# A change to a kernel

A Trainium2 kernel in raw Bass. Each change is traced through the code before it is run; then its result is given, and at the end why.

## The inputs

From the reference program:

~~~python
D_MODEL = 1024
BATCH = 1
SEQ = 512
DEPTH = 2
DEC_BATCH = 8
DEC_SEQ = 4
PAST_LEN = 2048
PAGE_SIZE = 128
N_MIXERS = 2
N_LRU_LAYERS = (DEPTH + 1) // 2
N_SWA_LAYERS = DEPTH // 2
D_RNN = D_MODEL
LRU_BLOCKS = 8
LRU_BLOCK = D_RNN // LRU_BLOCKS
CONV_W = 4
LRU_C = 8.0
N_HEADS = 16
HEAD_DIM = 64
N_KV_HEADS = 2
GROUP = N_HEADS // N_KV_HEADS
WINDOW = 128
BLK = WINDOW
QKV_DIM = (N_HEADS + 2 * N_KV_HEADS) * HEAD_DIM
D_FF = 4 * D_MODEL
ALPHA = (2.0 * DEPTH) ** 0.25
BETA = (8.0 * DEPTH) ** -0.25
LN_EPS = 1e-5
kernel_name = 'hybrid_rglru_swa_sink_decoder_step'
~~~

The reference program's inputs, by name, type and shape:

~~~text
x_prompt: float32 [1, 512, 1024]
x_sample: float32 [8, 4, 1024]
state_lru_h: float32 [1, 8, 1024]
state_lru_conv: float32 [1, 8, 3, 1024]
cache_swa_k: float32 [1, 8, 128, 2, 64]
cache_swa_v: float32 [1, 8, 128, 2, 64]
lru_w_x: float32 [1, 1024, 1024]
lru_b_x: float32 [1, 1024]
lru_w_y: float32 [1, 1024, 1024]
lru_b_y: float32 [1, 1024]
lru_conv_w: float32 [1, 4, 1024]
lru_conv_b: float32 [1, 1024]
lru_w_ga: float32 [1, 8, 128, 128]
lru_b_ga: float32 [1, 8, 128]
lru_w_gi: float32 [1, 8, 128, 128]
lru_b_gi: float32 [1, 8, 128]
lru_lam: float32 [1, 1024]
lru_w_out: float32 [1, 1024, 1024]
lru_b_out: float32 [1, 1024]
swa_w_qkv: float32 [1, 1024, 1280]
swa_b_qkv: float32 [1, 1280]
swa_sinks: float32 [1, 16]
swa_w_o: float32 [1, 1024, 1024]
swa_b_o: float32 [1, 1024]
mlp_w_up: float32 [2, 1024, 4096]
mlp_w_down: float32 [2, 4096, 1024]
ln1_g: float32 [2, 1024]
ln1_b: float32 [2, 1024]
ln2_g: float32 [2, 1024]
ln2_b: float32 [2, 1024]
~~~

## The kernel

This version passes the check below. Parts that the changes do not touch are left out, as marked.

~~~python
import numpy as np
import concourse.bass as bass
from concourse import mybir
from contextlib import ExitStack
F32 = mybir.dt.float32
F32R = mybir.dt.float32r
ALU = mybir.AluOpType
ACT = mybir.ActivationFunctionType
AX = mybir.AxisListType
D = 1024
SEQ, DEC_B, DEC_T = 512, 8, 4
NS = DEC_B * DEC_T
TOK = SEQ + NS
KT = D // 128
DFF = 4 * D
CHUNKS = DFF // 512
WIN = 128
NB = SEQ // WIN
NKV, GRP, HD = 2, 8, 64
# ... lines 20 to 22 left out
NEG = -1.0e30
HALF = [(0, 256), (256, TOK - 256)]
HW = TOK - 256
VEC = {}
# ... lines 27 to 33 left out
NVEC = _at
def step_width(T):
# ... lines 36 to 41 stand in the diff
def build(nc, xp_t, xs_t, vec, w_y, w_x, w_ga, w_gi, w_out, w_qkv, w_o, w_up, w_down,
          ck_t, cache_k, cache_v, y_t, small, k_p, v_p, k_s, v_s):
    ctx = ExitStack()
    with ctx:
        top = [nc.sbuf_base]
        def place(name, shape, dt, at=None):
            size = int(np.prod(shape[1:])) * 4
            if at is None:
                at = (top[0] + 31) // 32 * 32
                top[0] = at + size
            t = nc.alloc_sbuf_tensor_at(name, shape, dt, offset=at)
            t_at[name] = at
            return t
        t_at = {}
# ... lines 56 to 58 left out
        x_hi = place("x_hi", [128, KT, TOK], F32R)
        x_lo = place("x_lo", [128, KT, TOK], F32R)
        m_hi = place("m_hi", [128, KT, TOK], F32R)
        m_lo = place("m_lo", [128, KT, TOK], F32R)
        acc = place("acc", [128, KT, TOK], F32)
# ... lines 64 to 68 left out
        top[0] = t_at["gate_hi"] + 8 * HW * 4 + 4096
        ones = place("ones", [128, 128], F32)
# ... lines 71 to 77 stand in the diff
        xc_at = place("xc_even", [128, 2, HW], F32)
        th_g = place("th_g", [128, 2, HW], F32)
# ... lines 80 to 84 left out
        sqt = place("sqt", [128, 2, HW], F32, t_at["sq"])
# ... lines 86 to 110 left out
        v_t = place("v_t", [128, TOK], F32, t_at["m_lo"] + m_half)
        k_t = place("k_t", [128, TOK], F32, t_at["m_lo"] + m_half + 4 * TOK)
        v_tok = place("v_tok", [128, NB, 128], F32, t_at["m_lo"] + m_half + 8 * TOK)
        k_tok = place("k_tok", [128, 128], F32, t_at["m_lo"] + m_half + 8 * TOK + 2048)
# ... lines 115 to 125 stand in the diff
        def sem(name):
            return ctx.enter_context(nc.semaphore(name))
# ... lines 128 to 131 left out
        s_whi, s_wlo = sem("slab_hi_done"), sem("slab_lo_done")
        s_unit = sem("unit_done")
        s_evA, s_evV = sem("read_by_scalar"), sem("read_by_vector")
# ... lines 135 to 144 left out
        s_sqt, s_s1, s_s2 = sem("square_ready"), sem("sum_added"), sem("square_added")
        s_var, s_std = sem("variance_ready"), sem("deviation_ready")
        s_xhat, s_y, s_ylo, s_res = sem("normed"), sem("y_ready"), sem("y_lo_done"), sem("residual_done")
# ... lines 148 to 153 left out
        s_cache = sem("cache_loaded")
        s_tok = sem("token_major_transposed")
        s_tokc = sem("token_major_copied")
        s_sc, s_sm, s_max = sem("scores_done"), sem("scores_masked"), sem("max_ready")
        s_exp, s_den, s_nrm = sem("exp_done"), sem("denominators_ready"), sem("probs_normed")
        s_pt, s_pt_read = sem("probs_transposed"), sem("probs_t_copied")
        s_pv, s_ohi, s_olo = sem("values_done"), sem("mixed_hi"), sem("mixed_lo")
# ... lines 161 to 163 left out
        def psum(l, c, p, t):
            n = chunk_unit(l, c, {P1: 6, P6: 6, P7: 6, P4: 6, P5: 4, P3: 4, P2: 2}[p])
            return bank[:, (n + t) % BANKS, :]
        def V(name, a=0, n=1):
            at = VEC[name][0]
# ... lines 169 to 177 stand in the diff
                plan(("gate", s - 1), "AAAA")
            plan(("y", s), "AA")
# ... lines 180 to 187 stand in the diff
        def plan_mlp(l):
            plan(("ln", 2 * l, 1), "AV")
            plan(("first", l), "A" * 4 + "V" * 8 + "A" * 4 + "V" * 8)
            plan(("loop", l), ("AA-VAAAA-V-V---A" + "V" * 16) * (CHUNKS - 2))
# ... lines 192 to 209 left out
        def unit_of(name, L, h, m):
            if name == "down":
                return down_unit(L // 2, CHUNKS - 1, h, m)
            if h == 0:
                return mark[(name, L, 0)] + m
            return mark[(name, L, 1, 0)] + m if m < ahead(L) else mark[(name, L, 1, 1)] + m - ahead(L)
# ... lines 216 to 225 stand in the diff
            return sum(1 for r in reader[:n] if r == who)
        yv, xv, ov, qv, pv = (w.rearrange("(k p) c -> p k c", p=128) for w in (w_y, w_x, w_out, w_qkv, w_o))
# ... lines 228 to 231 left out
        job_at = {}
# ... lines 233 to 238 left out
        def arrive(k=1):
            st = turn[0] % STAGES
# ... lines 241 to 293 left out
        def frees(name, end, n=4):
            w = job_at[name][1]
            for k in range(n):
                free_at[w + k] = end
        for p in range(4):
            frees(("pair", p), mark[("y", 2 * p + 1)] + 2)
        for l in range(2):
            frees(("o", l, 0), unit_of("o", 2 * l, 1, 3) + 1)
            frees(("o", l, 1), unit_of("o", 2 * l, 1, 7) + 1)
            w0 = job_at[("mlp", l)][1]
            for c in range(CHUNKS):
                for k in range(4):
                    up_done = product_done(l, c, P4) if 0 < c < CHUNKS - 1 else up_unit(l, c, 1, 3) + 1
# ... lines 307 to 327 stand in the diff
                        src.rearrange("p (i q) -> p i q", i=2))
            return (dst[:, :, SEQ:TOK].rearrange("p i (b t) -> p b i t", t=DEC_T),
                    src.rearrange("p (b i t) -> p b i t", b=DEC_B, i=KT))
        @block.sync
        def _(sp):
            def put(st, src):
                n = int(np.prod(src.shape[1:]))
                dst = stage[:, st, 0:n]
                if len(src.shape) == 3:
                    dst = dst.rearrange("p (k c) -> p k c", k=src.shape[1])
                sp.dma_start(dst, src).then_inc(s_arrived[st], 16)
# ... lines 339 to 438 left out
        def _(act):
            A = nc.scalar.activation
            seq = [0]
            def ordered(ins):
                seq[0] += 1
                ins.then_inc(s_seqA, 1)
                return seq[0]
            def split(js):
                for j in js:
                    hi, _, raw = split_targets(j)
                    kind, w = jobs[j]
                    act.wait_ge(s_arrived[where[j][0]], where[j][1])
                    if kind == "w" and w >= SLOTS:
                        act.wait_ge(s_unit, free_at[w - SLOTS])
                    if kind == "g" and j >= 14:
                        act.wait_ge(s_unit, mark[("gate", 2 * ((j - 4) // 5) - 3)] + 4)
                    A(hi, raw, ACT.Copy).then_inc(s_whi, 1)
            def split_in(l, c, k, freed, i=0):
                j = split_no(l, c, k)
                hi, _, raw = split_targets(j)
# ... lines 459 to 462 left out
                act.wait_ge(s_unit, i * 32 + freed)
# ... lines 464 to 470 stand in the diff
                    if h == 0:
                        act.wait_ge(s_xa[k], 16)
                    elif k == 0:
# ... lines 474 to 581 left out
            def square(L, h, m):
                c0, n = HALF[h]
                pos = tile_pos(L, h, m)
# ... lines 585 to 591 stand in the diff
            act.wait_ge(s_evA, read_by(mark[("y", 7)] + 2, "A"))
            A(z[:, 1, :, :HW], z[:, 1, :, :HW], ACT.Gelu_apprx_tanh).then_inc(s_gelu, 1)
            square(0, 0, 2)
            square(0, 0, 3)
            chain_hi(7)
            def norm_stats(L, h):
                _, n = HALF[h]
# ... lines 599 to 605 left out
            def norm_apply(L, h, beside=lambda t: None):
                c0, n = HALF[h]
                idx = 2 * L + h
                for k in range(KT):
# ... lines 610 to 612 left out
                    if L < 3:
                        A(x_hi[:, k, c0:c0 + n], xhat, ACT.Identity, bias=b, scale=g)
                        A(xhat, xhat, ACT.Identity, bias=b, scale=g).then_inc(s_y, 1)
                    elif k % 2 == 0:
                        A(xhat, xhat, ACT.Identity, bias=b, scale=g).then_inc(s_yout[0], 1)
                    if k % 2:
                        beside(k // 2)
            def tiles(L, early, late):
                def beside(t):
# ... lines 622 to 628 stand in the diff
                    square(L, 1, m)
# ... lines 630 to 750 left out
            def qkv(g, h, ts=range(4)):
# ... lines 752 to 758 stand in the diff
                    else:
                        bq = dv[:, 4, i - 2:i - 1]
                        if h == 1:
                            ordered(A(q_s[:, :, i - 2, :], src[:, 256:n].rearrange("p (b t) -> p b t", t=DEC_T),
                                      ACT.Identity, bias=bq, scale=HD ** -0.5))
                        A(q_tile(i - 2)[:, c0:c0 + 256], src[:, 0:256], ACT.Identity, bias=bq, scale=HD ** -0.5)\
                            .then_inc(s_evA, 1)
            qj = [job_at[("qkv", g)][0] for g in range(3)]
            split([qj[1]])
            norm_stats(1, 1)
# ... lines 769 to 815 stand in the diff
            norm_apply(3, 1)
        @block.vector
        def _(dve):
            vt = nc.vector
            seq = [0]
            def ordered(ins):
                seq[0] += 1
                ins.then_inc(s_seqV, 1)
                dve.wait_ge(s_seqV, seq[0])
            def split(js):
                for j in js:
                    hi, lo, raw = split_targets(j)
                    dve.wait_ge(s_whi, j + 1)
                    vt.tensor_tensor(lo, raw, hi.bitcast(F32), ALU.subtract).then_inc(s_wlo, 1)
# ... lines 830 to 861 left out
            def token_sum_3(l, part):
                hi, lo = halves(0)
                if part == 0:
# ... lines 865 to 867 left out
                    vt.tensor_tensor(raw_a[:, :, 0:256], acc[:, 0:4, 256:512], hi, ALU.subtract).then_inc(s_seqV, 1)
                else:
                    dve.wait_ge(s_seqV, seq[0])
                    vt.tensor_tensor(raw_a[:, :, 0:256], raw_a[:, :, 0:256], lo, ALU.subtract).then_inc(s_ssum, 1)
            def token_sum_4(l):
                hi, lo = halves(4)
                dve.wait_ge(s_slo, 4 * l + 2)
                ordered(vt.tensor_tensor(raw_b[:, :, 0:256], hi, raw_b[:, :, 0:256], ALU.subtract))
                vt.tensor_tensor(raw_b[:, :, 0:256], raw_b[:, :, 0:256], lo, ALU.add).then_inc(s_ssum, 1)
            def token_lo(l, n, lo, hi, raw):
                dve.wait_ge(s_shi, 4 * l + n)
# ... lines 879 to 885 stand in the diff
                    dve.wait_ge(s_xhi, 4 * h + k + 1)
                    vt.tensor_tensor(x_lo[:, 2 * k:2 * k + 2, c0:c0 + n], acc[:, 2 * k:2 * k + 2, c0:c0 + n],
                                     x_hi[:, 2 * k:2 * k + 2, c0:c0 + n].bitcast(F32), ALU.subtract).then_inc(s_xlo, 1)
# ... lines 889 to 979 left out
            for s in range(8):
# ... lines 981 to 990 left out
                for k in range(CONV):
                    for t in range(2):
# ... lines 993 to 997 left out
                        else:
                            ins = vt.scalar_tensor_tensor(xp, u[:, t, k:k + 256], wk, xp, ALU.mult, ALU.add)
                        if h == 1:
# ... lines 1001 to 1005 left out
                            else:
                                ins = vt.scalar_tensor_tensor(xs, us[:, t, :, k:k + DEC_T], wk, xs, ALU.mult, ALU.add)
# ... lines 1008 to 1058 left out
            def norm_apply(L, h, after_low=lambda t: None, after_mult=lambda t: None, after_centre=lambda: None,
# ... lines 1060 to 1079 left out
                for t in range(4):
                    vt.tensor_tensor(pair(acc, t), pair(acc, t), wide(rstd), ALU.mult).then_inc(s_xhat, 1)
# ... lines 1082 to 1085 left out
            def add_tile(name, L, h, m):
                n0 = unit_of(name, L, h, m)
                tile_done(L, h, m, unit(n0), read_by(n0 + 1, "V"))
            def tiles(name, L, early, late):
                def beside(t):
# ... lines 1091 to 1097 stand in the diff
                for m in range(ahead(L)):
                    add_tile(name, L, 1, m)
# ... lines 1100 to 1281 left out
            qj = job_at[("qkv", 1)][0]
# ... lines 1283 to 1298 stand in the diff
                else:
                    mk = V("mask_rows", 0, 2 * w).rearrange("p (b c) -> p b c", b=2)
                    for v in range(2):
                        ins = vt.tensor_tensor(pr[:, 2 * v:2 * v + 2, :], src[:, 2 * v:2 * v + 2, :], mk, ALU.add)
                        if v == 0:
                            seq[0] += 1
# ... lines 1305 to 1338 stand in the diff
            norm_apply(3, 1)
        @block.gpsimd
        def _(pool):
            pt = nc.gpsimd
# ... lines 1343 to 1356 left out
            for s in range(8):
# ... lines 1358 to 1363 left out
                if s:
                    pool.wait_ge(s_unit, mark[("gate", s - 1)] + 4)
# ... lines 1366 to 1372 left out
            def add_square(L, h, m):
# ... lines 1374 to 1386 stand in the diff
                for k in range(KT):
                    a = acc[:, k, c0:c0 + n]
                    if L == 1:
                        pool.wait_ge(s_ylo, 8 * 3 + (k + 1 if h else 2))
                        pt.tensor_scalar(a, a, ALPHA, V("b_o", k), ALU.mult, ALU.add).then_inc(s_res, 1)
                    elif k % 2:
                        pool.wait_ge(s_xhat, 4 * idx + k // 2 + 1)
# ... lines 1394 to 1400 stand in the diff
            def mlp(l):
# ... lines 1402 to 1413 left out
            pool.dma_start(kc_t[:, :, :], ck_t).then_inc(s_cache, 16)
            pool.dma_start(vc[:, :, :], cache_v.rearrange("b s c -> s b c")).then_inc(s_cache, 16)
            pool.dma_start(k_s[:, 0:WIN - DEC_T, :], cache_k[:, DEC_T:WIN, :]).then_inc(s_kept, 16)
# ... lines 1417 to 1448 stand in the diff
                    mm(out, wh, xl, start=False, stop=False)
                    ins = mm(out, wl, xh, start=False, stop=(k == last))
                ins.then_inc(s_unit, 1)
# ... lines 1452 to 1457 left out
            def pair_unit(n, w0, t, h):
                free_bank(n)
                product(n, HALF[h][1], [(*slab(w0, k // 4, 256 * (k % 4) + 128 * t), *act_cols(x_hi, x_lo, k, h))
                                        for k in range(KT)])
            def quad_pieces(w0, t, h, hi=x_hi, lo=x_lo):
                return [(*slab(w0, k // 2, 512 * (k % 2) + 128 * t), *act_cols(hi, lo, k, h)) for k in range(KT)]
# ... lines 1464 to 1477 left out
            def norm_sums(L, h):
                _, n = HALF[h]
                n0 = mark[("ln", L, h)]
                pe.wait_ge(s_s1, tile_pos(L, h, 7) + 1)
                free_bank(n0)
                mm(bank[:, n0 % BANKS, :n], ones[:, :], sums[h][0][:, :n], start=True, stop=True).then_inc(s_unit, 1)
                pe.wait_ge(s_s2, tile_pos(L, h, 7) + 1)
                free_bank(n0 + 1)
                mm(bank[:, (n0 + 1) % BANKS, :n], ones[:, :], sums[h][1][:, :n], start=True, stop=True)\
                    .then_inc(s_unit, 1)
# ... lines 1488 to 1504 left out
            def group_by_half(n0, h, pieces_of, ready, middle=None, early=3):
                width = HALF[h][1]
                for t in range(4):
# ... lines 1508 to 1514 stand in the diff
                    if k == KT - 1:
                        ins.then_inc(s_unit, 1)
                for k in range(4):
                    for on in ready(k):
                        pe.wait_ge(*on)
                    for t in range(4):
                        step(t, k)
                    if middle and k == early:
                        middle()
                for t in range(4):
                    for k in range(4, KT):
                        if t == 0:
                            for on in ready(k):
                                pe.wait_ge(*on)
                        step(t, k)
# ... lines 1530 to 1567 left out
            def first_tiles(n0, j, pieces_of):
                def step(t, k):
                    one_step(n0, t, k, 0, pieces_of)
                for pair in ((0, 1), (2, 3)):
                    for t in pair:
                        free_bank(n0 + t)
                    for k in range(KT - 2):
                        pe.wait_ge(s_wlo, j + 1 + k // 2)
# ... lines 1576 to 1579 left out
                pe.wait_ge(s_wlo, j + 4)
                pe.wait_ge(s_plo, 7)
# ... lines 1582 to 1591 stand in the diff
                            n0 = unit_of("o", L, 0, m)
                            if m == 0:
                                first_tiles(n0, j, lambda t: quad_pieces(w0, t, 0, *src))
                            if m == 4:
# ... lines 1596 to 1617 stand in the diff
                for m in range(4):
                    down_bank(l, c, h, m, i)
                for k in range(4):
                    pe.wait_ge(s_hlo, i * 8 + (t0 + k + 1))
                    if h == 0 and 0 < c < CHUNKS - 1:
                        pe.wait_ge(s_wlo, i * SPLITS + (split_no(l, c, DOWN[k]) + 1))
                    elif h == 0:
                        pe.wait_ge(s_wlo, slabs_of(l, c) + 5 + k)
# ... lines 1626 to 1708 left out
            def mlp(l):
# ... lines 1710 to 1731 left out
                up(l, last, 1, w0, ts=(0,))
# ... lines 1733 to 1742 stand in the diff
                    w = step_width(T)
                    for v in range(2):
                        for e in range(2):
                            ins = mm(bank[:, b0 + v, 256 * e:256 * e + w],
# ... lines 1747 to 1752 stand in the diff
                                b = 4 * bq + j
                                out = bank[32 * j:32 * j + 32, b0 + v, 256 * bq:256 * bq + WIN + NS]
                                qs = q_s[HD * v:HD * v + HD, b, :, :]
                                mm(out[:, 0:WIN], qs, kc_t[HD * v:HD * v + HD, b, :], start=True, stop=True)
# ... lines 1757 to 1850 stand in the diff
           lru_w_x, lru_b_x, lru_w_y, lru_b_y, lru_conv_w, lru_conv_b,
# ... lines 1852 to 1873 left out
    rows = np.full((128, 2, WIN + NS), NEG, np.float32)
# ... lines 1875 to 1919 left out
~~~

## The check

Each version is built for the chip and then run in the instruction-level simulator with its race detector on. The run must end, and the outputs must be finite and agree with the reference within bounds. A version can fail by a data race, a semaphore race, a deadlock, NaN or inf, wrong values, a read of memory that it has not written, or a refusal by the build. The simulator fills memory that was never written with NaN and refuses most reads of bytes that still belong to an earlier tile.

## Change 1, to the kernel above

~~~diff
--- before.py
+++ after.py
@@ -36,6 +36,8 @@
     return WIN + NS if T == 16 else (WIN if T < 4 else 2 * WIN)
 def tile_pos(L, h, m):
     return 16 * L + 8 * h + m
+TILES = (0, 1, 2, 4, 5, 6, 3, 7, 8, 12, 9, 13, 10, 14, 11, 15, 16)
+PROBS = 3
 STAGES = 4
 SLOTS = 8
 BANKS = 8
@@ -71,7 +73,6 @@
         dv = place("dv", [128, 12, KT], F32)
         tiny = place("tiny", [128, 8, KT], F32)
         out_small = place("out_small", [128, KT, 9 * 4], F32)
-        scratch = (top[0] + 31) // 32 * 32
         z = place("z", [128, 2, 2, HW], F32)
         sq = place("sq", [128, 2, HW], F32)
         th_r = place("th_r", [128, 2, HW], F32)
@@ -115,11 +116,12 @@
         kv_new = place("kv_new", [NS, 2, 128], F32, t_at["m_lo"] + m_half + 8 * TOK + 2560)
         q_a = place("q_a", [128, 4, SEQ], F32, t_at["m_hi"])
         q_b = place("q_b", [128, 4, SEQ], F32, t_at["m_lo"])
-        probs = place("probs", [128, 4, 4, 256], F32, scratch)
+        probs = place("probs", [128, PROBS, 4, 256], F32, t_at["sq"])
+        sqt_late = place("sqt_late", [128, 2, HW], F32, t_at["z"] + 8 * HW)
         probs_t = place("probs_t", [128, 2, 2, 512], F32, t_at["gate_hi"])
         stat = place("stat", [128, 4, 8, 4], F32, t_at["xc_lo"])
         q_s = place("q_s", [128, DEC_B, KT, DEC_T], F32, t_at["xc_hi"])
-        assert scratch + 16384 <= top[0]
+        assert t_at["sq"] + PROBS * 4096 <= t_at["sum_b"]
         def q_tile(i):
             return (q_a if i < 4 else q_b)[:, i % 4, :]
         bank = ctx.enter_context(nc.psum_tensor("bank", [128, BANKS, 512], F32))
@@ -169,9 +171,16 @@
             return vecs[:, at + a:at + a + n]
         reader = []
         mark = {}
-        def plan(name, who):
+        special = {}
+        def plan(name, who, banks=()):
             mark[name] = len(reader)
+            for k, b in enumerate(banks):
+                special[len(reader) + k] = b
             reader.extend(who)
+        def bank_of(n):
+            return special[n] if n in special else n % BANKS
+        def used_before(n):
+            return max(k for k in range(n) if bank_of(k) == bank_of(n))
         for s in range(8):
             plan(("x", s), "AA")
             if s:
@@ -180,8 +189,8 @@
         plan(("gate", 7), "AAAA")
         def ahead(L):
             return 2 if L == 0 else 1
-        def plan_tiles(name, L):
-            plan((name, L, 0), "V" * 8)
+        def plan_tiles(name, L, banks=()):
+            plan((name, L, 0), "V" * 8, banks)
             plan((name, L, 1, 0), "V" * ahead(L))
             plan(("ln", L, 0), "AV")
             plan((name, L, 1, 1), "V" * (8 - ahead(L)))
@@ -216,10 +225,18 @@
         plan_tiles("o", 0)
         plan_mlp(0)
         plan(("ln", 1, 1), "AV")
-        for g, h in ((0, 0), (1, 0), (0, 1), (1, 1), (2, 0), (2, 1)):
-            plan(("qkv", g, h), "AAAA" if g < 2 else "AA")
-        mark["attention"] = len(reader)
-        plan_tiles("o", 2)
+        plan(("qkv", 0, 0), "AAAA")
+        plan(("qkv", 1, 0), "AAAA")
+        ab = [(mark[("qkv", 0, 0)] + k) % BANKS for k in range(BANKS)]
+        PV, FILL, SCORE, TRANS = (ab[0], ab[3]), ab[1:3], ab[4:6], ab[6:8]
+        plan(("qkv", 0, 1), "AAAA", ab[0:4])
+        plan(("qkv", 1, 1), "AA", FILL[0:2])
+        plan(("qkv", 2, 0), "AA", (PV[1], PV[1]))
+        plan(("qkv", 1, 1, 2), "AA", FILL[0:2])
+        plan(("qkv", 2, 1), "AA", FILL[0:2])
+        def qkv_unit(g, h, t):
+            return mark[("qkv", 1, 1, 2)] + t - 2 if (g, h) == (1, 1) and t >= 2 else mark[("qkv", g, h)] + t
+        plan_tiles("o", 2, [FILL[m % 2] for m in range(KT)])
         plan_mlp(1)
         plan(("ln", 3, 1), "AV")
         def read_by(n, who):
@@ -307,21 +324,25 @@
                     free_at[w0 + 8 * c + k] = up_done
                     free_at[w0 + 8 * c + 4 + k] = down_unit(l, c, 1, 7) + 1
         for g, n in enumerate((4, 4, 2)):
-            frees(("qkv", g), mark[("qkv", g, 1)] + n, n)
+            frees(("qkv", g), qkv_unit(g, 1, n - 1) + 1, n)
         def next_jobs(s):
             p, h = s // 2, s % 2
             j = (job_at[("pair", p + 1)] if p < 3 else job_at[("o", 0, 0)])[0]
             return range(j, j + 2) if h == 0 else range(j + 2, j + (5 if p < 3 else 4))
         def next_slabs(name):
             return range(job_at[name][0], job_at[name][0] + 4)
-        def score_bank(T):
-            return (mark["attention"] + 2 * (T % 2)) % BANKS
-        def trans_bank(kb):
-            return (mark["attention"] + 4 + kb) % BANKS
-        def pv_bank(T):
-            return (mark["attention"] + 6 + T % 2) % BANKS
-        def mixed(T, dst):
-            src = bank[:, pv_bank(T), 0:256]
+        def qk_units(T):
+            if T == 16:
+                return qkv_unit(2, 1, 1)
+            h, i = T // 8, 2 * (T % 4) + 3
+            return max(qkv_unit(0, h, 0), qkv_unit(i // 4, h, i % 4))
+        def w_o_slab(o):
+            return job_at[("o", 1, 0)][0] + o - 3 if 3 <= o < 11 else None
+        def mixed_now(o):
+            return () if o < 2 else (o - 1,) if o < 7 else (6, 7) if o == 7 else (o,)
+        def mixed(o, dst):
+            T = TILES[o]
+            src = bank[:, PV[o % 2], 0:256]
             if T < 16:
                 n, i = T // 4, 2 * (T % 4)
                 return (dst[:, i:i + 2, WIN * n:WIN * n + WIN],
@@ -464,7 +485,7 @@
                 A(hi, raw, ACT.Copy).then_inc(s_whi, 1)
             def unit(n):
                 act.wait_ge(s_unit, n + 1)
-                return bank[:, n % BANKS, :]
+                return bank[:, bank_of(n), :]
             def x_split(h, ks=range(4)):
                 c0, n = HALF[h]
                 for k in ks:
@@ -585,7 +606,7 @@
                 act.wait_ge(s_evV, read_by(unit_of("down" if L % 2 else "o", L, h, m) + 1, "V"))
                 if pos >= 2:
                     act.wait_ge(s_s2, pos - 1)
-                A(sqt[:, pos % 2, :n], acc[:, m, c0:c0 + n], ACT.Square).then_inc(s_sqt, 1)
+                A((sqt_late if L == 2 else sqt)[:, pos % 2, :n], acc[:, m, c0:c0 + n], ACT.Square).then_inc(s_sqt, 1)
             square(0, 0, 0)
             square(0, 0, 1)
             chain_root(7, last)
@@ -622,7 +643,7 @@
                     if t:
                         square(L, 1, 2 + t)
                         split(late[t - 1:t])
-                for m in range(4 if L == 0 else 0, KT):
+                for m in range(4 if L == 0 else KT, KT):
                     split(early[m:m + 1])
                     square(L, 0, m)
                 for m in range(ahead(L)):
@@ -752,7 +773,7 @@
                 c0, n = HALF[h]
                 for t in ts:
                     i = 4 * g + t
-                    src = unit(mark[("qkv", g, h)] + t)[:, :n]
+                    src = unit(qkv_unit(g, h, t))[:, :n]
                     if i < 2:
                         A((k_t if i == 0 else v_t)[:, c0:c0 + n], src, ACT.Identity, bias=V("b_qkv", i))\
                             .then_inc(s_evA, 1)
@@ -769,47 +790,61 @@
             split(range(qj[1] + 1, qj[1] + 4))
             qkv(0, 0)
             norm_apply(1, 1, lambda t: qkv(1, 0, [t]))
-            qkv(0, 1)
+            def exponentials(o):
+                w = step_width(TILES[o])
+                act.wait_ge(s_max, o + 1)
+                for e in range(4):
+                    pr = probs[:, o % PROBS, e, 0:w]
+                    ordered(A(pr, pr, ACT.Exp, bias=stat[:, o % 4, 1, e:e + 1], accum_out=stat[:, o % 4, 2, e:e + 1]))
+                A(stat[:, o % 4, 4, :], stat[:, o % 4, 3, :], ACT.Exp).then_inc(s_exp, 1)
+            def take_transposes(o):
+                act.wait_ge(s_pt, o + 1)
+                if o >= 2:
+                    act.wait_ge(s_pv, o - 1)
+                ins = A(probs_t[:, o % 2, 0, :], bank[:, TRANS[0], :], ACT.Copy)
+                if step_width(TILES[o]) > WIN:
+                    ordered(ins)
+                    rows = NS if TILES[o] == 16 else 128
+                    ins = A(probs_t[0:rows, o % 2, 1, :], bank[0:rows, TRANS[1], :], ACT.Copy)
+                ins.then_inc(s_pt_read, 1)
+            def take_mixed(o):
+                act.wait_ge(s_pv, o + 1)
+                dst, src = mixed(o, x_hi)
+                A(dst, src, ACT.Copy).then_inc(s_ohi, 1)
+            qkv(0, 1, [0])
+            exponentials(0)
+            qkv(0, 1, [1, 2, 3])
             split([qj[2], qj[2] + 1])
-            qkv(1, 1)
+            exponentials(1)
+            qkv(1, 1, [0])
+            exponentials(2)
+            qkv(1, 1, [1])
+            take_transposes(0)
+            qkv(2, 0, [0])
+            take_transposes(1)
+            exponentials(3)
             act.wait_ge(s_tok, 1)
-            A(v_tok[:, :, :], bank[:, score_bank(1), :].rearrange("p (n d) -> p n d", n=NB), ACT.Copy)\
+            A(v_tok[:, :, :], bank[:, FILL[0], :].rearrange("p (n d) -> p n d", n=NB), ACT.Copy).then_inc(s_tokc, 1)
+            act.wait_ge(s_tok, 2)
+            A(k_tok[:, :], bank[:, FILL[1], 0:128], ACT.Copy).then_inc(s_tokc, 1)
+            A(kv_new[:, :, :], bank[0:NS, FILL[1], 128:384].rearrange("p (n d) -> p n d", n=2), ACT.Copy)\
                 .then_inc(s_tokc, 1)
-            act.wait_ge(s_tok, 2)
-            A(k_tok[:, :], bank[:, score_bank(1) + 1, 0:128], ACT.Copy).then_inc(s_tokc, 1)
-            A(kv_new[:, :, :], bank[0:NS, score_bank(1) + 1, 128:384].rearrange("p (n d) -> p n d", n=2), ACT.Copy)\
-                .then_inc(s_tokc, 1)
-            oj = job_at[("o", 1, 0)][0]
-            def exponentials(T):
-                w = step_width(T)
-                act.wait_ge(s_max, T + 1)
-                for e in range(4):
-                    pr = probs[:, T % 4, e, 0:w]
-                    ordered(A(pr, pr, ACT.Exp, bias=stat[:, T % 4, 1, e:e + 1], accum_out=stat[:, T % 4, 2, e:e + 1]))
-                A(stat[:, T % 4, 4, :], stat[:, T % 4, 3, :], ACT.Exp).then_inc(s_exp, 1)
-            exponentials(0)
-            qkv(2, 0, range(2))
-            qkv(2, 1, range(2))
-            exponentials(1)
-            for it in range(17 + 2):
-                if it + 2 < 17:
-                    exponentials(it + 2)
-                if it < 17:
-                    act.wait_ge(s_pt, it + 1)
-                    if it >= 2:
-                        act.wait_ge(s_pv, it - 1)
-                    ins = A(probs_t[:, it % 2, 0, :], bank[:, trans_bank(0), :], ACT.Copy)
-                    if step_width(it) > WIN:
-                        ordered(ins)
-                        rows = NS if it == 16 else 128
-                        ins = A(probs_t[0:rows, it % 2, 1, :], bank[0:rows, trans_bank(1), :], ACT.Copy)
-                    ins.then_inc(s_pt_read, 1)
-                if it >= 2:
-                    act.wait_ge(s_pv, it - 1)
-                    dst, src = mixed(it - 2, x_hi)
-                    A(dst, src, ACT.Copy).then_inc(s_ohi, 1)
-                if it % 2 == 0 and it < 16:
-                    split([oj + it // 2])
+            qkv(2, 0, [1])
+            take_mixed(0)
+            for o in range(2, 17):
+                take_transposes(o)
+                if w_o_slab(o) is not None:
+                    split([w_o_slab(o)])
+                if o + 2 < 17:
+                    exponentials(o + 2)
+                if o in (2, 3):
+                    qkv(1, 1, [o])
+                elif o in (5, 6):
+                    qkv(2, 1, [o - 5])
+                for v in mixed_now(o):
+                    take_mixed(v)
+                if 8 <= o < 16:
+                    square(2, 0, o - 8)
             tiles(2, (), next_slabs(("mlp", 1)))
             mlp(1)
             norm_stats(3, 1)
@@ -879,7 +914,7 @@
                 vt.tensor_tensor(lo, raw, hi.bitcast(F32), ALU.subtract).then_inc(s_slo, 1)
             def unit(n):
                 dve.wait_ge(s_unit, n + 1)
-                return bank[:, n % BANKS, :]
+                return bank[:, bank_of(n), :]
             def x_split(h, ks=range(4)):
                 c0, n = HALF[h]
                 for k in ks:
@@ -1091,7 +1126,7 @@
                     add_tile(name, L, 1, 3 + t)
                     if t:
                         split(late[t - 1:t])
-                for m in range(4 if L == 0 else 0, KT):
+                for m in range(4 if L == 0 else KT, KT):
                     add_tile(name, L, 0, m)
                     if m % 2:
                         split(early[m // 2:m // 2 + 1])
@@ -1283,16 +1318,15 @@
             split([qj])
             norm_stats(1, 1)
             norm_apply(1, 1, after_centre=lambda: split([qj + 1, qj + 2]), after_root=lambda: split([qj + 3]))
-            split(range(qj + 4, qj + 6))
-            oj = job_at[("o", 1, 0)][0]
-            def mask_max(T):
+            def mask_max(o):
+                T = TILES[o]
                 w = step_width(T)
-                st = stat[:, T % 4]
-                dve.wait_ge(s_sc, T + 1)
-                if T >= 4:
-                    dve.wait_ge(s_pt, T - 3)
-                pr = probs[:, T % 4, :, 0:w]
-                src = bank[:, score_bank(T):score_bank(T) + 2, :].rearrange("p v (i c) -> p (v i) c", i=2)[:, :, 0:w]
+                st = stat[:, o % 4]
+                dve.wait_ge(s_sc, o + 1)
+                if o >= PROBS:
+                    dve.wait_ge(s_pt, o - PROBS + 1)
+                pr = probs[:, o % PROBS, :, 0:w]
+                src = bank[:, SCORE[0]:SCORE[0] + 2, :].rearrange("p v (i c) -> p (v i) c", i=2)[:, :, 0:w]
                 if T < 16:
                     mk = V("mask", 2 * WIN - w, w).rearrange("p (o c) -> p o c", o=1).broadcast_to([128, 4, w])
                     vt.tensor_tensor(pr, src, mk, ALU.add).then_inc(s_sm, 1)
@@ -1305,34 +1339,45 @@
                             ins.then_inc(s_seqV, 1)
                     ins.then_inc(s_sm, 1)
                 sink = V("sinks", 4 * (T % 4), 4) if T < 16 else V("sink_rows", 0, 4)
-                dve.wait_ge(s_sm, T + 1)
+                dve.wait_ge(s_sm, o + 1)
                 ordered(vt.tensor_reduce(st[:, 0, :], pr, AX.X, ALU.max))
                 ordered(vt.tensor_tensor(st[:, 0, :], st[:, 0, :], sink, ALU.max))
                 seq[0] += 1
                 vt.tensor_tensor(st[:, 3, :], sink, st[:, 0, :], ALU.subtract).then_inc(s_seqV, 1)
                 vt.tensor_scalar(st[:, 1, :], st[:, 0, :], -1.0, None, ALU.mult).then_inc(s_max, 1)
-            def denominators(T):
-                st = stat[:, T % 4]
-                dve.wait_ge(s_exp, T + 1)
+            def denominators(o):
+                st = stat[:, o % 4]
+                dve.wait_ge(s_exp, o + 1)
                 ordered(vt.tensor_tensor(st[:, 5, :], st[:, 2, :], st[:, 4, :], ALU.add))
                 vt.reciprocal(st[:, 6, :], st[:, 5, :]).then_inc(s_den, 1)
+            def mixed_lo(o):
+                dve.wait_ge(s_ohi, o + 1)
+                dst, src = mixed(o, x_lo)
+                hi, _ = mixed(o, x_hi)
+                vt.tensor_tensor(dst, src, hi.bitcast(F32), ALU.subtract).then_inc(s_olo, 1)
             mask_max(0)
             mask_max(1)
             denominators(0)
+            split(range(qj + 4, qj + 6))
             mask_max(2)
             denominators(1)
-            for it in range(17 + 2):
-                if it + 3 < 17:
-                    mask_max(it + 3)
-                if it + 2 < 17:
-                    denominators(it + 2)
-                if it >= 2:
-                    dve.wait_ge(s_ohi, it - 1)
-                    dst, src = mixed(it - 2, x_lo)
-                    hi, _ = mixed(it - 2, x_hi)
-                    vt.tensor_tensor(dst, src, hi.bitcast(F32), ALU.subtract).then_inc(s_olo, 1)
-            dve.wait_ge(s_wlo, oj + 8)
-            dve.wait_ge(s_res, 16)
+            mask_max(3)
+            denominators(2)
+            mask_max(4)
+            denominators(3)
+            mixed_lo(0)
+            for o in range(2, 17):
+                if o + 3 < 17:
+                    mask_max(o + 3)
+                if o == 8:
+                    dve.wait_ge(s_res, 16)
+                if 8 <= o < 16:
+                    add_tile("o", 2, 0, o - 8)
+                for v in mixed_now(o):
+                    mixed_lo(v)
+                if o + 2 < 17:
+                    denominators(o + 2)
+            dve.wait_ge(s_wlo, job_at[("o", 1, 0)][0] + 8)
             tiles("o", 2, (), next_slabs(("mlp", 1)))
             mlp(1)
             norm_stats(3, 1)
@@ -1374,13 +1419,14 @@
                 _, n = HALF[h]
                 pos = tile_pos(L, h, m)
                 s2 = sums[h][1]
+                squares = sqt_late if L == 2 else sqt
                 pool.wait_ge(s_sqt, pos + 1)
                 if pos:
                     pool.wait_ge(s_s2, pos)
                 if m == 0:
-                    pt.tensor_copy(s2[:, :n], sqt[:, pos % 2, :n]).then_inc(s_s2, 1)
+                    pt.tensor_copy(s2[:, :n], squares[:, pos % 2, :n]).then_inc(s_s2, 1)
                 else:
-                    pt.tensor_tensor(s2[:, :n], sqt[:, pos % 2, :n], s2[:, :n], ALU.add).then_inc(s_s2, 1)
+                    pt.tensor_tensor(s2[:, :n], squares[:, pos % 2, :n], s2[:, :n], ALU.add).then_inc(s_s2, 1)
             def residual(L, h):
                 c0, n = HALF[h]
                 idx = 2 * L + h
@@ -1394,7 +1440,7 @@
                         pt.tensor_scalar(a, a, V("ln_g", L * KT + k), V("ln_b", L * KT + k), ALU.mult, ALU.add)\
                           .then_inc(s_yout[1], 1)
             def tiles(L):
-                for pos in range(2 * KT):
+                for pos in range(KT if L else 0, 2 * KT):
                     if (L, pos) == (0, 4):
                         low_product(7)
                     add_square(L, pos // KT, pos % KT)
@@ -1417,32 +1463,37 @@
             pool.dma_start(v_s[:, 0:WIN - DEC_T, :], cache_v[:, DEC_T:WIN, :]).then_inc(s_kept, 16)
             pool.dma_start(small, out_small[:, :, :]).then_inc(s_kept, 16)
             mlp(0)
-            oj = job_at[("o", 1, 0)][0]
-            for T in range(17):
-                w = step_width(T)
-                pool.wait_ge(s_den, T + 1)
+            def normalise(o):
+                w = step_width(TILES[o])
+                pool.wait_ge(s_den, o + 1)
                 for e in range(4):
-                    pr = probs[:, T % 4, e, 0:w]
-                    pt.tensor_scalar(pr, pr, stat[:, T % 4, 6, e:e + 1], 1.0, ALU.mult, ALU.mult).then_inc(s_nrm, 1)
-                if T in (1, 3, 5, 7, 9, 11, 13, 16):
-                    j = oj + T // 2 - T // 16
+                    pr = probs[:, o % PROBS, e, 0:w]
+                    pt.tensor_scalar(pr, pr, stat[:, o % 4, 6, e:e + 1], 1.0, ALU.mult, ALU.mult).then_inc(s_nrm, 1)
+            for o in range(4):
+                normalise(o)
+            for o in range(2, 17):
+                j = w_o_slab(o)
+                if j is not None:
                     hi, lo, raw = split_targets(j)
                     pool.wait_ge(s_whi, j + 1)
                     pool.wait_ge(s_wlo, j)
                     pt.tensor_tensor(lo, raw, hi.bitcast(F32), ALU.subtract).then_inc(s_wlo, 1)
+                if 8 <= o - 1 < 16:
+                    add_square(2, 0, o - 9)
+                if o + 2 < 17:
+                    normalise(o + 2)
             tiles(2)
             mlp(1)
         @block.tensor
         def _(pe):
             mm = nc.tensor.matmul
             def free_bank(n):
-                prev = n - BANKS
-                if prev >= floor[0]:
+                if n >= BANKS:
+                    prev = used_before(n)
                     who = reader[prev]
                     pe.wait_ge(s_evA if who == "A" else s_evV, read_by(prev + 1, who))
-            floor = [0]
             def product(n, width, pieces):
-                out = bank[:, n % BANKS, :width]
+                out = bank[:, bank_of(n), :width]
                 last = len(pieces) - 1
                 for k, (wh, wl, xh, xl) in enumerate(pieces):
                     mm(out, wh, xh, start=(k == 0), stop=False)
@@ -1508,7 +1559,7 @@
                     free_bank(n0 + t)
                 def step(t, k):
                     wh, wl, xh, xl = pieces_of(t)[k]
-                    out = bank[:, (n0 + t) % BANKS, :width]
+                    out = bank[:, bank_of(n0 + t), :width]
                     mm(out, wh, xh, start=(k == 0), stop=False)
                     mm(out, wh, xl, start=False, stop=False)
                     ins = mm(out, wl, xh, start=False, stop=(k == KT - 1))
@@ -1582,10 +1633,17 @@
                 for t in range(4):
                     for k in range(KT - 2, KT):
                         step(t, k)
-            def project(l, between={}):
+            def late_tile(m):
+                j, w0 = job_at[("o", 1, m // 4)]
+                n0 = unit_of("o", 2, 0, m)
+                pe.wait_ge(s_wlo, j + 4)
+                pe.wait_ge(s_olo, 8)
+                free_bank(n0)
+                product(n0, HALF[0][1], quad_pieces(w0, m % 4, 0))
+            def project(l):
                 L = 2 * l
                 src = (m_hi, m_lo) if l == 0 else (x_hi, x_lo)
-                for h in range(2):
+                for h in range(l, 2):
                     for m in range(KT):
                         j, w0 = job_at[("o", l, m // 4)]
                         if l == 0 and h == 0:
@@ -1596,22 +1654,20 @@
                                 group_by_half(n0, 0, lambda t: quad_pieces(w0, t, 0, *src),
                                               lambda k: ((s_wlo, j + 1 + k // 2),))
                             continue
-                        if h == 0 and m % 4 == 0:
-                            pe.wait_ge(s_wlo, j + 4)
                         if (h, m) == (1, ahead(L)):
                             norm_sums(L, 0)
                         if l == 0 and m < 2 and h == 1:
                             if m == 0:
                                 two_tiles(unit_of("o", L, 1, 0), lambda t: quad_pieces(w0, t, 1, *src))
                             continue
-                        if l == 1 and h == 0 and m in (0, 4, 6):
-                            pe.wait_ge(*((s_sm, 17) if m == 0 else (s_pt_read, 17) if m == 4 else (s_olo, 17)))
+                        if l == 1 and m == 0:
+                            pe.wait_ge(s_sm, 17)
+                            pe.wait_ge(s_pt_read, 17)
+                            pe.wait_ge(s_olo, 17)
                         n0 = unit_of("o", L, h, m)
                         free_bank(n0)
                         pieces = quad_pieces(w0, m % 4, h, *src)
                         product(n0, HALF[h][1], pieces)
-                        if h == 0 and m in between:
-                            between[m]()
             def down(l, c, h, w0, i=0):
                 t0 = (CHUNKS * l + c) * 8 + 4 * h + 2
                 width = HALF[h][1]
@@ -1733,10 +1789,13 @@
                 norm_sums(2 * l + 1, 0)
                 up(l, last, 1, w0, ts=(1, 2, 3))
                 down(l, last, 1, w0)
-            def scores(T):
-                b0 = score_bank(T)
-                if T >= 2:
-                    pe.wait_ge(s_sm, T - 1)
+            def scores(o):
+                T, b0 = TILES[o], SCORE[0]
+                if o:
+                    pe.wait_ge(s_sm, o)
+                    pe.wait_ge(s_evA, read_by(qk_units(T) + 1, "A"))
+                else:
+                    pe.wait_ge(s_evA, read_by(qkv_unit(1, 0, 1) + 1, "A"))
                 if T < 16:
                     n = T // 4
                     lo = 0 if n == 0 else WIN * (n - 1)
@@ -1747,6 +1806,7 @@
                                      q_tile(2 * (T % 4) + e)[HD * v:HD * v + HD, WIN * n:WIN * n + WIN],
                                      k_t[HD * v:HD * v + HD, lo:lo + w], start=True, stop=True)
                 else:
+                    pe.wait_ge(s_cache, 32)
                     for v in range(2):
                         for bq in range(2):
                             for j in range(4):
@@ -1757,94 +1817,95 @@
                                 ins = mm(out[:, WIN:WIN + NS], qs, k_t[HD * v:HD * v + HD, SEQ:TOK],
                                          start=True, stop=True)
                 ins.then_inc(s_sc, 1)
-            def transposes(T):
-                w = step_width(T)
-                pe.wait_ge(s_nrm, 4 * T + 4)
-                if T:
-                    pe.wait_ge(s_pt_read, T)
+            def transposes(o):
+                w = step_width(TILES[o])
+                pe.wait_ge(s_nrm, 4 * o + 4)
+                if o:
+                    pe.wait_ge(s_pt_read, o)
                 for kb in range(2 if w > WIN else 1):
                     wk = min(WIN, w - WIN * kb)
                     for e in range(4):
-                        ins = nc.tensor.transpose(bank[0:wk, trans_bank(kb), 128 * e:128 * e + 128],
-                                                  probs[:, T % 4, e, WIN * kb:WIN * kb + wk], ident)
+                        ins = nc.tensor.transpose(bank[0:wk, TRANS[kb], 128 * e:128 * e + 128],
+                                                  probs[:, o % PROBS, e, WIN * kb:WIN * kb + wk], ident)
                 ins.then_inc(s_pt, 1)
-            def values(T):
-                pe.wait_ge(s_pt_read, T + 1)
-                if T >= 2:
-                    pe.wait_ge(s_olo, T - 1)
+            def values(o):
+                T = TILES[o]
+                pe.wait_ge(s_pt_read, o + 1)
+                if o >= 2:
+                    pe.wait_ge(s_olo, o - 1)
+                else:
+                    pe.wait_ge(s_tokc, 3)
+                if o == 1:
+                    pe.wait_ge(s_evA, read_by(qkv_unit(2, 0, 1) + 1, "A"))
                 for v in range(2):
-                    out = bank[HD * v:HD * v + HD, pv_bank(T), 0:256]
+                    out = bank[HD * v:HD * v + HD, PV[o % 2], 0:256]
                     if T < 16:
                         n = T // 4
                         blocks = [n] if n == 0 else [n - 1, n]
                         for kb, blk in enumerate(blocks):
                             ins = mm(out, v_tok[:, blk, HD * v:HD * v + HD],
-                                     probs_t[:, T % 2, kb, 256 * v:256 * v + 256],
+                                     probs_t[:, o % 2, kb, 256 * v:256 * v + 256],
                                      start=(kb == 0), stop=(kb == len(blocks) - 1))
                     else:
                         for b in range(DEC_B):
                             at = 128 * (2 * v + b // 4) + 32 * (b % 4)
                             mm(out[:, 32 * b:32 * b + 32], vc[:, b, HD * v:HD * v + HD],
-                               probs_t[:, T % 2, 0, at:at + 32], start=True, stop=False)
+                               probs_t[:, o % 2, 0, at:at + 32], start=True, stop=False)
                             ins = mm(out[:, 32 * b:32 * b + 32], kv_new[:, 1, HD * v:HD * v + HD],
-                                     probs_t[0:NS, T % 2, 1, at:at + 32], start=False, stop=True)
+                                     probs_t[0:NS, o % 2, 1, at:at + 32], start=False, stop=True)
                 ins.then_inc(s_pv, 1)
             project(0)
             mlp(0)
-            def qkv(g, h, only=None):
+            def qkv_group(g, h, middle=None):
                 j, w0 = job_at[("qkv", g)]
-                nu = 4 if g < 2 else 2
-                n0 = mark[("qkv", g, h)]
-                if h == 0 and g == 1:
-                    group_by_half(n0, h, lambda t: quad_pieces(w0, t, h), lambda k: ((s_wlo, j + k // 2 + 1),))
+                group_by_half(qkv_unit(g, h, 0), h, lambda t: quad_pieces(w0, t, h),
+                              lambda k: ((s_wlo, j + k // 2 + 1), (s_ylo, 8 * (2 + h) + k + 1)), middle)
+            def qkv(g, h, t):
+                j, w0 = job_at[("qkv", g)]
+                n0 = qkv_unit(g, h, t)
+                if g == 2:
+                    pe.wait_ge(s_wlo, j + 2)
+                    pair_unit(n0, w0, t, h)
                     return
-                if h == 0 and g == 2 and not only:
-                    pe.wait_ge(s_wlo, j + nu)
-                if g == 0:
-                    group_by_half(n0, h, lambda t: quad_pieces(w0, t, h),
-                                  lambda k: ((s_wlo, j + k // 2 + 1), (s_ylo, 8 * (2 + h) + k + 1)),
-                                  (lambda: norm_sums(1, 1)) if h == 0 else None)
-                    return
-                if g == 2:
-                    pair_unit(n0 + only, w0, only, h)
-                    return
-                for t in range(nu):
-                    free_bank(n0 + t)
-                    product(n0 + t, HALF[h][1], quad_pieces(w0, t, h))
-            for g, h in ((0, 0), (1, 0), (0, 1), (1, 1)):
-                qkv(g, h)
+                free_bank(n0)
+                product(n0, HALF[h][1], quad_pieces(w0, t, h))
             ident = V("ident", 0, 128)
-            tb = score_bank(1)
+            qkv_group(0, 0, lambda: norm_sums(1, 1))
+            qkv_group(1, 0)
+            qkv_group(0, 1, lambda: scores(0))
+            scores(1)
+            qkv(1, 1, 0)
+            scores(2)
+            qkv(1, 1, 1)
+            pe.wait_ge(s_evA, read_by(qkv_unit(1, 0, 3) + 1, "A"))
+            transposes(0)
+            scores(3)
             qkv(2, 0, 0)
-            pe.wait_ge(s_evA, read_by(mark[("qkv", 2, 0)], "A"))
-            pe.wait_ge(s_evV, read_by(mark[("qkv", 2, 0)], "V"))
-            scores(0)
+            transposes(1)
+            scores(4)
+            pe.wait_ge(s_evA, read_by(qkv_unit(2, 0, 0) + 1, "A"))
             for n in range(NB):
-                ins = nc.tensor.transpose(bank[:, tb, 128 * n:128 * n + 128], v_t[:, 128 * n:128 * n + 128], ident)
+                ins = nc.tensor.transpose(bank[:, FILL[0], 128 * n:128 * n + 128], v_t[:, 128 * n:128 * n + 128], ident)
             ins.then_inc(s_tok, 1)
-            nc.tensor.transpose(bank[:, tb + 1, 0:128], k_t[:, SEQ - 128:SEQ], ident)
-            nc.tensor.transpose(bank[0:NS, tb + 1, 128:256], k_t[:, SEQ:TOK], ident)
-            nc.tensor.transpose(bank[0:NS, tb + 1, 256:384], v_t[:, SEQ:TOK], ident).then_inc(s_tok, 1)
+            nc.tensor.transpose(bank[:, FILL[1], 0:128], k_t[:, SEQ - 128:SEQ], ident)
+            nc.tensor.transpose(bank[0:NS, FILL[1], 128:256], k_t[:, SEQ:TOK], ident)
+            nc.tensor.transpose(bank[0:NS, FILL[1], 256:384], v_t[:, SEQ:TOK], ident).then_inc(s_tok, 1)
             qkv(2, 0, 1)
-            pe.wait_ge(s_tokc, 3)
-            scores(1)
-            qkv(2, 1, 0)
-            qkv(2, 1, 1)
-            scores(2)
-            pe.wait_ge(s_evA, read_by(mark["attention"], "A"))
-            scores(3)
-            for T in range(16):
-                transposes(T)
-                if T == 12:
-                    pe.wait_ge(s_cache, 32)
-                if T + 4 < 17:
-                    scores(T + 4)
-                if T:
-                    values(T - 1)
-            floor[0] = mark["attention"]
-            transposes(16)
-            values(15)
-            project(1, {1: lambda: values(16)})
+            values(0)
+            for o in range(2, 17):
+                transposes(o)
+                if o + 3 < 17:
+                    scores(o + 3)
+                if o in (2, 3):
+                    pe.wait_ge(s_tokc, 1 if o == 2 else 3)
+                    qkv(1, 1, o)
+                elif o in (5, 6):
+                    qkv(2, 1, o - 5)
+                elif 8 <= o < 16:
+                    late_tile(o - 8)
+                for v in mixed_now(o):
+                    values(v)
+            project(1)
             mlp(1)
             norm_sums(3, 1)
 def kernel(x_prompt, x_sample, state_lru_h, state_lru_conv, cache_swa_k, cache_swa_v,
~~~

### Trace

1. Hunks in order.
- Constants: `TILES` (order of the 17 attention steps) and `PROBS = 3`.
- SBUF: `scratch` goes; `probs` moves to `t_at["sq"]` with 3 slots; `sqt_late` is new at `t_at["z"] + 8 * HW`; a new assert.
- Plan: `special`, `bank_of`, `used_before`. qkv units are regrouped, `PV, FILL, SCORE, TRANS` are fixed banks, and `o` tiles of L=2, half 0 go to `FILL`.
- Helpers: `frees`, `qk_units`, `w_o_slab`, `mixed_now`, `mixed`.
- Scalar: `square` picks its buffer; qkv is interleaved with exponentials, transposes, mixing, splits and squares.
- Vector: `mask_max`, `denominators`, `mixed_lo`, and `add_tile` inside the loop.
- Pool: `normalise`, slab lows, `add_square` inside the loop.
- Tensor: `free_bank`, `late_tile`, single score bank pair, new order.

2. Space. z holds 2·2·288·4 = 4608 bytes. `sqt_late` starts 2304 into it and is 2304 long, so it ends at `sq` (4608 is a multiple of 32). `probs` is 3·4096 = 12288 bytes from `sq`. The lines placing `sum_b` are left out, so the sum cannot be formed; the assert guards that end.

3. Does the `s_unit` order match the plan? The plan is (0,0)×4, (1,0)×4, (0,1)×4, (1,1)×2, (2,0)×2, (1,1,2)×2, (2,1)×2, o×8. Tensor issues the three groups, `qkv(1,1,0)`, `qkv(1,1,1)`, `qkv(2,0,0)`, `qkv(2,0,1)`, then t=2,3 at o=2,3, (2,1) at o=5,6, and `late_tile(0..7)` at o=8..15. These agree. Scalar's reads follow the same order, so `read_by(..., "A")` counts are right. The total stays 20 qkv units, so later default banks keep their numbers.

4. Are banks free at each new use? With `ab` = banks of the first eight units, `scores(0)` writes ab[4], ab[5] after `read_by(qkv_unit(1, 0, 1) + 1, "A")`, which is exactly those two. It sits inside group (0,1), whose open accumulations are in ab[0..3]; the Trainium skill (PSUM) says a first matmul clears bits over its own bank only. `transposes(0)` waits for (1,0,3), hence ab[6], ab[7].

5. `FILL` = ab[1], ab[2]: `qkv(1,1,0)` has `used_before` = (0,1,1). The v/k transposes wait for the read of (2,0,0), which follows both (1,1) reads. `qkv(1,1,2)` waits `s_tokc` 1 and `qkv(1,1,3)` waits 3, covering the copies that the plan does not list. `late_tile(0)` waits for (2,1,0); `late_tile(2)` for `add_tile` of m=0. PV[0] was read as (0,1,0); `values(1)` waits for the read of (2,0,1) in ab[3]. Later uses wait `s_olo >= o - 1`.

6. Can default units after the loop hit SCORE, TRANS or PV, which `used_before` does not know? `project(1)` at m=0 waits `s_sm` 17, `s_pt_read` 17 and `s_olo` 17. The same three waits of the old `project(1)` are thus moved there.

7. Mixing overwrites x. Does any qkv still need it? `values(0)` follows `qkv(2, 0, 1)`; matmuls complete in program order per the Trainium skill (TensorE), so `s_pv` 1 implies half 0 was consumed. `TILES[0:8]` is {0,1,2,4,5,6,3,7}, all half 0. The first half-1 tile is o=8, after `qkv(2,1,1)` at o=6. `late_tile` waits `s_olo` 8: all eight half-0 tiles, every k.

8. Score inputs. o=1: T=1, i=5 gives (1,0,1), and `q_tile(2)`, `q_tile(3)` are i=4,5. o=6: T=3, i=9 gives (2,0,1). o=8: T=8 gives (0,1,3). o=12: T=10, i=7 gives (1,1,3), done at o=3. o=14: T=11 gives (2,1,1). T=16 also gives (2,1,1) and waits `s_cache` 32. All are issued earlier.

9. Slot reuse of `probs`: `mask_max(3)` waits `s_pt` 1 (transposes 0 read slot 0); `mask_max(16)` waits `s_pt` 14. `stat` with 4 slots is covered by the same wait, since normalise(o-4) precedes transposes(o-4). `probs_t[o%2]` is rewritten after `s_pv >= o - 1`. At o=7 that is 6, values(5) at o=6; at o=8 it is 7, supplied by the doubled `(6, 7)` trip.

10. Deadlock, start. Tensor's `scores(2)` needs `s_sm` 2. `scores(3)` needs `mask_max(2)`, which follows Vector's `split(range(qj + 4, qj + 6))`, which needs Scalar's split after `qkv(0, 1, [1, 2, 3])`. That split needs unit (0,1,3), already issued. Scalar's `exponentials(2)` needs `mask_max(2)`, needing only `scores(2)` and the split. `take_transposes(0)` then feeds `transposes(1)`. `exponentials(3)` needs `scores(3)`, ahead of the token transposes. `values(0)` needs `s_tokc` 3, given before Scalar waits on (2,0,1). No cycle.

11. Deadlock, middle (o=8). Tensor: transposes(8) needs normalise(8), Pool trip 6. `scores(11)` needs `s_sm` 11, Vector trip 7. Vector's `mask_max(11)` needs transposes(8); `add_tile` needs `late_tile(0)`; Scalar's `square` needs that `add_tile`. Pool consumes the square at trip 9. Scalar's square m=2 at trip 10 needs `s_s2` 33, Pool trip 9, which needs only the split and squares of trips 8 and 9.

12. Deadlock, end. `mask_max(16)` is Vector trip 13, `scores(16)` Tensor trip 13, exponentials and normalise(16) trip 14, transposes(16) trip 16; Pool's last `add_square` (m=7, trip 16) uses the square of trip 15. Closed.

13. W_o slabs. Slab 2 at o=5 takes a qkv-1 slot, freed at unit (1,1,3), o=3. Slab 6 at o=9 needs (2,1,1), o=6. Pool's `pool.wait_ge(s_wlo, j)` orders its increments after Vector's two, so no mixed count. `late_tile` m=0 at o=8 needs slabs 0..3, from trips 3..6; m=4 at o=12 needs slabs up to trip 10.

14. Old squares against `probs`: sqt of L=1 is at `sq`. `norm_sums(1, 1)` waits its last `s_s2`, and `scores(0)`, hence `mask_max(0)`, comes after. Writer and reader of L=2 squares both name `sqt_late`, and `pool.wait_ge(s_sqt, pos + 1)` makes Pool read after its bytes are written. The sums' placement is left out.

15. `tiles(2)` now skips half 0 on Scalar, Vector and Pool alike, matching trips 8..16; `s_s2` continues at 40. Vector's `s_res` 16 wait keeps `add_tile` behind the residual.

16. Weighing: no fault follows from the printed lines. The riskiest access is the early overwrite of x_hi by `take_mixed(0)`, closed by `act.wait_ge(s_pv, o + 1)` with `values(0)` behind `qkv(2, 0, 1)`. What remains is hidden aliasing of z and the sums. The forecast is that it passes.

Verdict before the run: it passes the check (chance of passing: 80 in 100).

### Result

The version passed the check. It also gave the right result on a Trainium2 chip.

## Why change 1 passed

A near version failed with a data race:

~~~text
PsumBankConflict: PSUM bank conflict (core 0): PE WRITE(bank) and the earlier Activation READ(bank) both use PSUM bank 5, partitions 0-31, and nothing orders them: the earlier instruction is Activation instruction #470 and engine PE is only synchronized with Activation instructions through #469.
Prior Instruction I-1541 : ACT Activation wait:S[unit_done]>=334 out=[dt.float32@q_a_107_set+1536:[[2048, 128], [1, 256]]] in=[dt.float32@bank_set+2560:[[4096, 128], [1, 256]], dt.float32@dv_63_set+35:[[96, 128], [1, 1]], 0.125, 0] func=ActivationFunctionType.Identity  update:S[read_by_scalar]++1
[cut]
~~~

From that version to this one (the hunks that bear on the fault; 6 others are left out):

~~~diff
--- before.py
+++ after.py
@@ -1794,5 +1794,7 @@
                 if o:
                     pe.wait_ge(s_sm, o)
-                pe.wait_ge(s_evA, read_by(qk_units(T) + 1, "A"))
+                    pe.wait_ge(s_evA, read_by(qk_units(T) + 1, "A"))
+                else:
+                    pe.wait_ge(s_evA, read_by(qkv_unit(1, 0, 1) + 1, "A"))
                 if T < 16:
                     n = T // 4
~~~

The easiest place to break is `scores(0)`. It runs as `middle` of group (0,1) and writes SCORE, which is `ab[4:6]`. Those banks last held units (1,0,0) and (1,0,1), and score writes bypass `free_bank`. The line that keeps this right is `pe.wait_ge(s_evA, read_by(qkv_unit(1, 0, 1) + 1, "A"))`.

The near version waited `qk_units(T)` there. For T=0, `i` is 3, so it waited only for unit (0,0,3): the inputs were ready, but that wait did not cover the last reads of the two banks.

The message fits. The read at `bank_set+2560` is 2560/512 = bank 5, and its output `q_a_107_set+1536` is q tile 3 (i=5), so unit (1,0,1). `unit_done` >= 334 makes it unit 333, and 333 % 8 = 5. The PE instruction is not named; it is likely the v=1 write of `scores(0)`.

"Through #469" also fits, likely because the `s_ylo` wait for k=3 reaches Scalar's k=3 normalisation, while `beside(1)` reads (1,0,1) just after it.

The deciding rule is in the Trainium skill's PSUM page and the message: two engines on one bank and quadrant must be ordered. The skill calls such a collision a hardware error; the near version's behaviour on the chip is not shown.

The trace in hindsight. Step 4 decided it: it names the `qkv_unit(1, 0, 1)` wait and ties it to ab[4] and ab[5]. Step 16 instead ranks the x_hi overwrite as riskiest.

Step 10 is false in "needing only `scores(2)` and the split": Vector also passes `denominators(0)`, which waits `s_exp` 1. Step 11 is false in "needs only the split and squares of trips 8 and 9": Pool first runs `normalise(10)`, which waits `s_den` 11, and its `add_square` of m=0 uses the square of trip 8 alone. Neither adds a cycle.

Step 13 relies on the left-out job and slot order. Steps 2, 14 and 16 leave hidden aliasing open; the pass shows no harm from it in this run.

To carry over. When a change pins PSUM banks and overlaps phases, check that the waits before each direct bank write cover two separate things: its inputs being ready, and the last reader of every bank it writes being done.
